# A change to a kernel

A Trainium2 kernel in Tile. Each change is traced through the code before it is run; then its result is given, and at the end why.

## The inputs

From the reference program:

~~~python
D_MODEL = 1024
BATCH = 1
SEQ = 512
DEPTH = 1
GRID_W = 64
N_HEADS = 8
HEAD_DIM = 64
ATTN_WIDTH = N_HEADS * HEAD_DIM
CONV_WIDTH = D_MODEL // 2
CONV_K = 3
WIN_ROWS_MAX = 8
WIN_COLS = 16
Q_COL_BLOCK = 16
KEY_COL_SPAN = 32
D_FF = 4 * D_MODEL
EPS = 1e-6
NEG_INF = -1e30
PROJ_SPLITS = [ATTN_WIDTH, ATTN_WIDTH, ATTN_WIDTH, CONV_WIDTH, CONV_WIDTH, CONV_WIDTH, D_MODEL]
PROJ_WIDTH = 3 * ATTN_WIDTH + 3 * CONV_WIDTH + 2 * D_MODEL
DEPTH_2 = 2
N_A_LAYERS = DEPTH_2 // 2
N_B_LAYERS = DEPTH_2 - N_A_LAYERS
D_FF_2 = 2816
RMS_EPS = 1e-6
RWKV_HEAD = 64
RWKV_HEADS = D_MODEL // RWKV_HEAD
DECAY_LORA = 64
AAA_LORA = 64
GATE_LORA = 128
GN_EPS = 64e-5
ATT_HEAD = 64
Q_HEADS = D_MODEL // ATT_HEAD
KV_HEADS = 4
GROUP = Q_HEADS // KV_HEADS
WINDOW = 128
BLOCK = 128
KV_WIDTH = KV_HEADS * ATT_HEAD
MASK_VALUE = -1e30
_drawn_inputs = setup_inputs
def setup_inputs(seed=0):
    out = dict(first_inputs(seed))
    for name, value in second_inputs(seed + 1).items():
        if name != "x":
            out[name + "_2"] = value
    return out
def setup_inputs(seed=0):
    import zlib
    import numpy as np
    out = dict(_drawn_inputs(seed))
    spreads = {}
    factors = {'q_norm_g': 8.0,
     'k_norm_g': 8.0,
     'rwkv_w1_2': 8.0,
     'rwkv_w2_2': 8.0,
     'rwkv_gn_b_2': 3.492,
     'attn_b_q_2': 8.0}
    for name, (base, spread) in spreads.items():
        noise = np.random.default_rng([zlib.crc32(name.encode()), seed]).standard_normal(out[name].shape)
        drawn = base * np.exp(spread * noise) if base else spread * noise
        out[name] = __import__('jax').numpy.asarray(drawn.astype(out[name].dtype))
    for name, factor in factors.items():
        out[name] = (out[name] * factor).astype(out[name].dtype)
    return out
~~~

## The kernel

This version passes the check below. Parts that the changes do not touch are left out, as marked.

~~~python
import bisect
import heapq
import math
from contextlib import ExitStack
import numpy as np
import concourse.bass as bass
import concourse.tile as tile
from concourse import mybir
from concourse._compat import with_exitstack
F32 = mybir.dt.float32
F32R = mybir.dt.float32r
I32 = mybir.dt.int32
AF = mybir.ActivationFunctionType
ALU = mybir.AluOpType
AX = mybir.AxisListType
PSUM = bass.MemoryType.PSUM
P = 128
T = 512
D = 1024
DC = D // P
# ... lines 21 to 26 stand in the diff
BANKS = {"m": 4, "t": 4}
URGENT = {"task": 1000, "gn_task": 1000, "run": 1000}
_VEC = {}
def _vec_layout():
    col = 0
    for name, n in [
        ("norm1_g", 8), ("norm2_g", 8), ("norm_g", 96), ("conv_w", 12), ("qk_g", 2), ("mu", 48),
        ("a0", 8), ("k_k", 8), ("k_a", 8), ("r_k", 8), ("gn_g", 8), ("gn_b", 8), ("kv_norm_g", 8),
        ("b_k", 2), ("b_q", 8), ("b_o", 8),
    ]:
        _VEC[name] = col
        col += n
    return col
NVEC = _vec_layout()
C_ID, C_ONES, C_BONES, C_UBLK, C_MA, C_SWA, C_SEL = 0, 128, 256, 384, 512, 640, 896
NCST = C_SEL + 1
R_BV, R_SINK = 0, 256
NROW = R_SINK + 16
class _Lane:
    def __init__(self):
        self.s, self.e = [], []
    def place(self, ready, dur):
        s, e = self.s, self.e
        i, t = bisect.bisect_right(e, ready), ready
        if i < len(s) and s[i] <= t:
            t, i = e[i], i + 1
        first, begin = i, t
        while i < len(s) and s[i] - t < dur:
            dur -= s[i] - t
            t, i = e[i], i + 1
        t += dur
        end = t
        if i > first or (first > 0 and e[first - 1] >= begin):
            if first > 0 and e[first - 1] >= begin:
                first -= 1
                begin = s[first]
            end = max(t, e[i - 1])
        s[first:i] = [begin]
        e[first:i] = [end]
        return t
class _Emit:
    SLACK = 1.1
    RINGS = {"wr": 3, "wh": 5, "wl": 5}
    def __init__(self):
        self.now, self.q, self.n, self.inside = 0.0, [], 0, False
        self.seq, self.begun = {}, set()
        self.last = self.hot = 0.0
        self.lanes = {k: _Lane() for k in ("act", "vt", "gp", "hw", "dma")}
        self.w, self.r, self.slot, self.ring, self.banks = {}, {}, {}, {}, {k: [] for k in BANKS}
# ... lines 76 to 81 stand in the diff
        name = ap.tensor.name
        width = ap.ap[0][0]
        if ap.space == bass.MemoryType.DRAM or width < 512:
            return [name]
        c0 = ap.offset % width
        c1 = c0 + sum((n - 1) * s for s, n in ap.ap[1:])
        return [(name, i) for i in range(c0 * 2 // width, c1 * 2 // width + 1)]
    def ready(self, aps):
        return max((self.w.get(k, 0.0) for ap in aps for k in self.keys(ap)), default=0.0)
    def avail(self, aps):
        return max((self.slot.get(ap.tensor.name, 0.0) if ap.space == PSUM else self.ready([ap]) for ap in aps), default=0.0)
    def new(self, ap, tag):
        name, t = ap.tensor.name, 0.0
        if tag in self.RINGS:
            ring = self.ring.setdefault(tag, [])
            if len(ring) >= self.RINGS[tag]:
                t = self.r.get(ring[-self.RINGS[tag]], 0.0)
            ring.append(name)
        elif tag in BANKS:
            banks = self.banks[tag]
            if len(banks) == BANKS[tag]:
                old = min(banks, key=lambda n: self.r.get(n, 1e9))
                t = self.r.get(old, 0.0)
                banks.remove(old)
            banks.append(name)
        elif tag == "a" and self.slots is not None and self.slots:
            t = heapq.heappop(self.slots)
        self.slot[name] = t
        for k in self.keys(ap):
            self.w[k] = t
    def free(self, tiles, n):
        if self.slots is not None:
            for t in [self.r.get(ap.tensor.name, 0.0) for ap in tiles] + [self.now] * n:
                heapq.heappush(self.slots, t)
    def gate(self, outs, t):
        return max([t] + [self.seq.get(ap.tensor.tag, 0.0) for ap in outs if self.is_new(ap)])
    @staticmethod
    def is_dram(ap):
        return ap.space == bass.MemoryType.DRAM
    def is_new(self, ap):
        return not self.is_dram(ap) and ap.tensor.name not in self.begun
    def begin(self, outs, t):
        for ap in outs:
            if self.is_new(ap):
                self.begun.add(ap.tensor.name)
                self.seq[ap.tensor.tag] = max(self.seq.get(ap.tensor.tag, 0.0), t)
    def done(self, outs, aps, t, lat):
        for ap in aps:
            n = ap.tensor.name
            self.r[n] = max(self.r.get(n, 0.0), t)
        for ap in outs:
            for k in self.keys(ap):
                self.w[k] = max(self.w.get(k, 0.0), t + lat) if self.is_dram(ap) else t + lat
    def op(self, eng, name, outs, ins):
        n = 1
        for d in (ins[0] if name == "tensor_reduce" else outs[0]).shape[1:]:
            n *= d
        small = sum(ap.shape[-1] == 1 for ap in ins[1:] if len(ap.shape) == 2)
        if eng == "act":
            dur = (0.05 if ins[0].space == PSUM else 0.094) + n / 1200.0 + 0.093 * small
        elif eng == "gp":
            dur = 0.14 + n * (0.0021 if name == "tensor_tensor" else 0.0002 if name == "memset" else 0.0035)
        else:
            fast = name == "memset" or (name in ("tensor_scalar", "tensor_copy") and ins[0].space != PSUM)
            dur = 0.07 + n / (1920.0 if fast else 960.0) + 0.06 * (small > 0)
        ready = self.gate(outs, self.ready(outs + ins))
        t = self.lanes[eng].place(ready, dur)
        if self.urgent:
            t = min(t, ready + dur + 0.2)
        self.begin(outs, t - dur)
        self.done(outs, outs + ins, t, 0.1)
    def dma(self, out, in_):
        n = 4
        for d in out.shape:
            n *= d
        t = self.lanes["hw"].place(self.gate([out], self.ready([in_] if self.is_dram(out) else [out, in_])), 0.46)
        self.begin([out], t - 0.46)
        t = self.lanes["dma"].place(t + 0.6, n / 340e3 + 0.05)
        self.done([out], [out, in_], t, 1.4)
    def tile_time(self, out, lhsT, dur):
        rows, cols = (ap.ap[0][1] for ap in (lhsT, out))
        shape = (64 if rows == 64 else 32 if rows <= 32 else 128, 64 if cols == 64 else 32 if cols <= 32 else 128)
        pos = (lhsT.offset // lhsT.ap[0][0], out.offset // out.ap[0][0])
        if shape != self.shape:
            dur += 0.09
        elif pos != self.pos:
            dur *= 0.5
        self.shape, self.pos = shape, pos
        return dur
    def pe(self, out, ins, dur):
        start = max(self.now, self.avail([out] + ins))
        if start > self.last + 2.0:
            self.hot = start
# ... lines 175 to 188 stand in the diff
            wait = next(gen)
        except StopIteration:
            handle["done"] = True
            return
        finally:
            self.urgent = 0
        if isinstance(wait, float):
# ... lines 196 to 207 stand in the diff
                self._one()
            elif t <= self.now:
                break
            elif self.step():
                pass
# ... lines 213 to 220 stand in the diff
        while not cond():
            if (self.q and self.q[0][0] <= self.now) or not self.step(not self.q):
                self._one()
        self.inside = False
    def step(self, force=False):
        if self.back is None or self.stepping:
            return False
        if self.want is not None:
            ok = self.want() if callable(self.want) else (force or self.avail(self.want) <= self.now)
            if not ok:
                return False
        self.stepping, inside, self.inside = True, self.inside, False
        try:
            self.want = next(self.back)
        except StopIteration:
            self.back = self.want = None
        finally:
            self.stepping, self.inside = False, inside
        return True
    def run(self, gen):
        for want in gen:
            if callable(want):
                self.until(want)
            else:
                self.need(*want)
class _Engine:
    def __init__(self, em, tc, eng, name):
        self.em, self.tc, self.eng, self.name = em, tc, eng, name
    def __getattr__(self, op):
        fn = getattr(self.eng, op)
        def call(*args, **kw):
            named = [("out" if i == 0 else "in", v) for i, v in enumerate(args)] + list(kw.items())
            aps = [(k, v) for k, v in named if isinstance(v, bass.AP)]
            outs = [v for k, v in aps if k in ("out", "accum_out")]
            ins = [v for k, v in aps if k not in ("out", "accum_out")]
            if op == "dma_start":
                self.em.dma(outs[0], ins[0])
            else:
                self.em.op(self.name, op, outs, ins)
            if not self.em.urgent or op == "dma_start":
                return fn(*args, **kw)
            with self.tc.high_priority(offset=self.em.urgent):
# ... lines 263 to 265 left out
def tile_net(ctx: ExitStack, tc: tile.TileContext, a: dict, out: bass.AP, dbg=None, stop=None):
    nc = tc.nc
    dbg = dbg or {}
    cpool = ctx.enter_context(tc.tile_pool(name="cpool", bufs=1))
    apool = ctx.enter_context(tc.tile_pool(name="apool", bufs=NA))
    wpool = ctx.enter_context(tc.tile_pool(name="wpool", bufs=5))
    spool = ctx.enter_context(tc.tile_pool(name="spool", bufs=24))
    hpool = ctx.enter_context(tc.tile_pool(name="hpool", bufs=8))
    psum = ctx.enter_context(tc.tile_pool(name="psum", bufs=1, space=PSUM))
    dram = ctx.enter_context(tc.tile_pool(name="dram", bufs=1, space=bass.MemoryType.DRAM))
    uid = [0]
    def nm(s):
        uid[0] += 1
        return f"{s}{uid[0]}"
    live, peak = [0], [0]
    def A(dt=F32):
        live[0] += 1
        peak[0] = max(peak[0], live[0])
        t_ = apool.tile([P, T], dt, tag="a", name=nm("a"))
        em.new(t_, "a")
        return t_
    def free(*tiles, n=0):
        live[0] -= len(tiles) + n
        em.free(tiles, n)
    def room(n):
        return live[0] + n <= NA - KEEP
    def S():
        return spool.tile([P, 64], F32, tag="s", name=nm("s"))
    def H():
        return HX()[:, 0:256]
    def HX():
        return hpool.tile([P, 260], F32, tag="h", name=nm("h"))
    def PS(side=None):
        tag = "t" if (em.inside if side is None else side) else "m"
        t_ = psum.tile([P, T], F32, tag=tag, name=nm(tag), bufs=BANKS[tag])
        em.new(t_, tag)
        return t_
    def dump(name, ap):
        if name in dbg:
            dma(out=dbg[name], in_=ap)
    em = _Emit()
    vt, gp, act = _Engine(em, tc, nc.vector, "vt"), _Engine(em, tc, nc.gpsimd, "gp"), _Engine(em, tc, nc.scalar, "act")
    dma = _Engine(em, tc, nc.sync, "sync").dma_start
    MUL, ADD, SUB, MAX = ALU.mult, ALU.add, ALU.subtract, ALU.max
    HALF = (slice(0, 256), slice(256, 512))
    FULL = slice(0, 512)
    cst = cpool.tile([P, NCST], F32, name="cst")
    vec = cpool.tile([P, NVEC], F32, name="vec")
    row = cpool.tile([P, NROW], F32, name="row")
    ident = cst[:, C_ID : C_ID + 128]
    ones = cst[:, C_ONES : C_ONES + 128]
    onecol = cst[:, C_ONES : C_ONES + 1]
    bones = cst[:, C_BONES : C_BONES + 128]
    ublk = cst[:, C_UBLK : C_UBLK + 128]
    mA = cst[:, C_MA : C_MA + 128]
    swam = cst[:, C_SWA : C_SWA + 256]
    def V(name, i=0):
        c = _VEC[name] + i
        return vec[:, c : c + 1]
    def mm(out_, lhsT, rhs, start=True, stop=True):
        nc.tensor.matmul(out_, lhsT=lhsT, rhs=rhs, start=start, stop=stop)
        n = 1
# ... lines 328 to 342 stand in the diff
        if scale is None:
            act.activation(out=out_, in_=in_, func=AF.Copy)
        else:
            act.activation(out=out_, in_=in_, func=AF.Copy, scale=scale)
    def wload(src, n, rows=P, eng=None):
        raw = wpool.tile([P, 1024], F32, tag="wr", name=nm("wr"), bufs=3)
        hi = wpool.tile([P, 1024], F32R, tag="wh", name=nm("wh"))
        lo = wpool.tile([P, 1024], F32R, tag="wl", name=nm("wl"))
        for t_, tag in ((raw, "wr"), (hi, "wh"), (lo, "wl")):
            em.new(t_, tag)
        dma(out=raw[:rows, :n], in_=src)
        copy(hi[:rows, :n], raw[:rows, :n])
        tt(eng or vt, lo[:rows, :n], raw[:rows, :n], hi[:rows, :n].bitcast(F32), SUB)
        return hi, lo
    def split_into(pair, src, cols=FULL, scale=None, eng=None):
        hi, lo = pair[0][:, cols], pair[1][:, cols]
        copy(hi, src, scale)
        if scale is None:
            tt(eng or vt, lo, src, hi.bitcast(F32), SUB)
        else:
            vt.scalar_tensor_tensor(out=lo, in0=src, scalar=scale, in1=hi.bitcast(F32), op0=MUL, op1=SUB)
    def pair():
        return A(F32R), A(F32R)
    def split(src, scale=None, eng=None):
        pr = pair()
        split_into(pr, src, FULL, scale, eng)
        return pr
    def gemm(ps, w, n, ks, xs, cols=FULL, first=None, last=None, eng=None):
        first, last = ks[0] if first is None else first, ks[1] - 1 if last is None else last
        hi, lo = wload(w[n, :, ks[0] * 128 : ks[1] * 128], (ks[1] - ks[0]) * 128, eng=eng)
        for k in range(*ks):
            sl = slice((k - ks[0]) * 128, (k - ks[0] + 1) * 128)
            em.need(ps[:, cols], hi[:, sl], lo[:, sl], xs[k][0][:, cols], xs[k][1][:, cols])
            mm3(ps[:, cols], hi[:, sl], lo[:, sl], xs[k][0][:, cols], xs[k][1][:, cols], k == first, k == last)
    def gemm_head(w, ns, xs, ready):
        pss = [PS() for _ in ns]
        ws = [wload(w[n], 1024) for n in ns]
        for hf in range(2):
            em.until(lambda: ready(hf))
            cols = HALF[hf]
            for k in range(DC):
                sl = slice(k * 128, (k + 1) * 128)
# ... lines 385 to 389 left out
        per = 1024 // ncol
# ... lines 391 to 402 left out
    def rsqrt_(y, v, tmp):
        vt.tensor_scalar(out=y.bitcast(I32), in0=v.bitcast(I32), scalar1=1, scalar2=None, op0=ALU.logical_shift_right)
        vt.tensor_scalar(out=y.bitcast(I32), in0=y.bitcast(I32), scalar1=-1.0, scalar2=float(0x5F3759DF), op0=MUL, op1=ADD)
        for _ in range(3):
# ... lines 407 to 409 left out
    class Stat:
# ... lines 411 to 415 left out
        def add(self, src, cols=FULL, eng=None):
            hs = [hf for hf in range(2) if cols in (FULL, HALF[hf])]
            if self.first[hs[0]]:
                act.activation(out=self.acc[:, cols], in_=src, func=AF.Square)
                for hf in hs:
                    self.first[hf] = False
            else:
                q = A()
                act.activation(out=q[:, cols], in_=src, func=AF.Square)
                tt(eng or gp, self.acc[:, cols], self.acc[:, cols], q[:, cols], ADD)
                free(q)
        def task(self, hf, bcast=True):
            b = slice(2 * hf, 2 * hf + 2)
            yield (self.acc[:, HALF[hf]],)
            ps = PS()
            for j in (2 * hf, 2 * hf + 1):
                mm(ps[:, j : j + 1], self.acc[:, j * 128 : (j + 1) * 128], onecol)
            y, v, t_ = self.s[:, 0:4][:, b], self.s[:, 4:8][:, b], self.s[:, 8:12][:, b]
            if self.pre is None:
                vt.tensor_scalar(out=v, in0=ps[:, b], scalar1=1.0 / D, scalar2=self.eps, op0=MUL, op1=ADD)
            else:
                pre = self.pre[:, b]
                vt.scalar_tensor_tensor(out=v, in0=ps[:, b], scalar=1.0 / D, in1=pre, op0=MUL, op1=MUL)
                tt(vt, v, v, pre, MUL)
                vt.tensor_scalar(out=v, in0=v, scalar1=self.eps, scalar2=None, op0=ADD)
            rsqrt_(y, v, t_)
            if self.pre is not None or self.post is not None:
                vt.scalar_tensor_tensor(out=y, in0=y, scalar=1.0 if self.post is None else self.post,
                                        in1=ones[:, 0:2] if self.pre is None else self.pre[:, b], op0=MUL, op1=MUL)
            if bcast:
                d = H()
                tt(vt, d.rearrange("p (j t) -> p j t", j=2), ident.unsqueeze(1).broadcast_to([P, 2, 128]),
                   y.unsqueeze(2).broadcast_to([P, 2, 128]), MUL)
                yield (d,)
                ps = PS()
                mm(ps[:, 0:256], ones, d)
                if self.rb is None:
                    self.rb = A()
                copy(self.rb[:, HALF[hf]], ps[:, 0:256])
            self.ready[hf] = True
        def all(self):
            return self.ready[0] and self.ready[1]
    def when(cond, fn):
        def g():
            while not cond():
                yield 0.25
            fn()
        return em.spawn(g())
    def attention(units, depth):
        state = {"next": 0, "busy": 0}
        def run(u):
            yield from u()
            state["busy"] -= 1
        while state["next"] < len(units) or state["busy"]:
            while state["busy"] < depth and state["next"] < len(units):
                em.spawn(run(units[state["next"]]))
                state["next"] += 1
                state["busy"] += 1
            yield 0.1
    t_ = H()
    gp.memset(t_, 0.0)
    copy(t_[:, 0:1], t_[:, 0:1])
    ps = PS()
    for _ in range(WARM):
        mm(ps[:, 0:256], t_[:, 0:128], t_)
    x, xs, wq = [], [], {}
    for c in range(DC):
        x.append(A())
        dma(out=x[c], in_=a["x"][:, c * T : (c + 1) * T])
        if c == 0:
            dma(out=vec, in_=a["vec"])
        for k, n in {0: ((0, 1), (1, 1)), 2: ((2, 2),), 4: ((4, 2),)}.get(c, ()):
            hi, lo = wload(a["w_qkv"][0][:, k * 512 : (k + n) * 512], n * 512)
            for i in range(n):
                wq[k + i] = (hi[:, i * 512 : (i + 1) * 512], lo[:, i * 512 : (i + 1) * 512])
# ... lines 491 to 496 stand in the diff
        st.add(x[c], eng=vt if c % 2 else gp)
    for hf in range(2):
        em.spawn(st.task(hf))
    y1, y1s = st.y, []
    def squared():
        t_ = S()
        tt(vt, t_[:, 0:4], y1, y1, MUL)
        y1s.append(t_)
    when(st.all, squared)
    def qk_part(part, pss):
        raw, ss = [], S()
        for j in range(4):
            sq = A()
            act.activation(out=sq, in_=pss[j], func=AF.Square)
            r = A()
            vt.tensor_copy(r, pss[j])
            raw.append(r)
            vt.tensor_reduce(out=ss[:, 8 * j : 8 * j + 8], in_=sq.rearrange("p (h d) -> p h d", h=8), axis=AX.X, op=ADD)
        while not y1s:
            yield 0.25
        s2 = S()
        f, tmp, v = s2[:, 0:32], s2[:, 32:64], ss[:, 0:32]
        v3, f3 = (t_.rearrange("p (j h) -> p j h", j=4) for t_ in (v, f))
        tt(vt, v3, v3, y1s[0][:, 0:4].unsqueeze(2).broadcast_to([P, 4, 8]), MUL)
        vt.tensor_scalar(out=v, in0=v, scalar1=1.0 / 64, scalar2=1e-6, op0=MUL, op1=ADD)
        rsqrt_(f, v, tmp)
        vt.scalar_tensor_tensor(out=f3, in0=f3, scalar=0.125 if part == 0 else 1.0,
                                in1=y1.unsqueeze(2).broadcast_to([P, 4, 8]), op0=MUL, op1=MUL)
        for j in range(4):
            t3 = raw[j].rearrange("p (h d) -> p h d", h=8)
            tt(vt, t3, t3, f[:, 8 * j : 8 * j + 8].unsqueeze(2).broadcast_to([P, 8, 64]), MUL)
        for c in range(4):
            ps = PS()
            yield (ps, *raw)
            for j in range(4):
                transpose(ps[:, j * 128 : (j + 1) * 128], raw[j][:, c * 128 : (c + 1) * 128])
            t_ = A()
            copy(t_, ps, V("qk_g", part))
            qkT[part].append(t_)
    qkT = [[], []]
    hs = []
    for part in range(2):
        pss = [PS() for _ in range(4)]
# ... lines 540 to 542 left out
    pss = [PS() for _ in range(4)]
    gemm_n(pss, a["w_qkv"][2], xs)
    em.until(st.all)
    rb = st.rb
    vN = []
    for j in range(4):
        t_ = A()
        copy(t_, pss[j], y1[:, j : j + 1])
# ... lines 551 to 553 left out
        t_ = A()
# ... lines 555 to 557 left out
    em.until(lambda: all(h_["done"] for h_ in hs))
# ... lines 559 to 563 left out
    def na_unit(hp, j):
        HE = [(e, slice(64 * e, 64 * e + 64)) for e in range(2)]
        def unit():
# ... lines 567 to 573 left out
            for e, pr in HE:
                mm(pss[e][:, 0:256], qs[pr, :], ks[pr, :])
# ... lines 576 to 584 left out
            yield tuple(s2)
# ... lines 586 to 590 left out
            copy(pT, pt)
# ... lines 592 to 595 left out
            for kc in range(2):
                for e, pr in HE:
                    hd = 2 * hp + e
                    mm(po[pr, j * 128 : (j + 1) * 128], vg[G0[j] + 2 * kc][:, hd * 64 : hd * 64 + 64],
# ... lines 600 to 606 left out
    with tc.tile_pool(name="bpool", bufs=4) as bias_p:
# ... lines 608 to 610 left out
        for i in range(4):
# ... lines 612 to 620 left out
            copy(cv, z, w1)
# ... lines 622 to 633 left out
        em.until(lambda: att["done"])
# ... lines 635 to 654 left out
        t_ = A()
        tt(gp, natural(t_), rows_first(sg[0]), rows_first(sg[1]), ADD)
        mg.append(split(t_, eng=gp))
    h = []
    for c in range(DC):
        t_ = A()
        dma(out=t_, in_=a["x_nat"][:, c * T : (c + 1) * T])
        h.append(t_)
    class Entry:
        def __init__(self, gname=None, gidx=0):
            self.gname, self.gidx = gname, gidx
            self.xs = [pair() for _ in range(DC)] if gname else None
            self.st = Stat()
            self.n = [0, 0]
        def add(self, c, cols=FULL):
            if self.xs:
                split_into(self.xs[c], h[c][:, cols], cols, V(self.gname, self.gidx + c))
            self.st.add(h[c][:, cols], cols)
            for hf in range(2):
                if cols in (FULL, HALF[hf]):
                    self.n[hf] += 1
                    if self.n[hf] == DC:
                        em.spawn(self.st.task(hf))
# ... lines 678 to 680 left out
    for n in range(DC - 3):
# ... lines 682 to 684 left out
        en.add(n)
    ws = [wload(a["w_o"][n], 1024) for n in range(DC - 3, DC)]
    pss = [PS() for _ in ws]
    for hf in range(2):
        cols = HALF[hf]
        for n, ps, (hi, lo) in zip(range(DC - 3, DC), pss, ws):
# ... lines 691 to 694 left out
            en.add(n, cols)
# ... lines 696 to 700 left out
    def fetch_half(d, hf):
        hs = []
        for n in range(0, DC, 2):
            t_ = A()
            dma(out=t_.rearrange("p (c t) -> p c t", c=2), in_=d[n : n + 2, :, HALF[hf]].rearrange("c p t -> p c t"))
            hs += [t_[:, HW], t_[:, 256:512]]
        return hs
    class Half:
        def __init__(self, st, hf, gidx):
            self.st, self.hf, self.gidx, self.xs = st, hf, gidx, []
        def add(self, c, src):
            x_ = A(F32R)
            self.xs.append((x_[:, HW], x_[:, 256:512]))
            split_into(self.xs[c], src, HW, V("norm_g", self.gidx + c))
            self.st.add(src, HALF[self.hf])
            if self.full():
                em.spawn(self.st.task(self.hf))
        def full(self):
            return len(self.xs) == DC
    def ffn_half(layer, i, v, so, end):
        hf, st = v.hf, v.st
# ... lines 722 to 725 left out
        for gi, (lo_, hi_) in enumerate(groups):
            hid, ws = {}, []
            def hidden(j, ps):
                def fn():
                    live[0] -= 1
                    s_, x_ = H(), A(F32R)
                    tt(vt, s_, ps[:, HW], st.rb[:, HALF[hf]], MUL)
# ... lines 733 to 737 left out
            for j in range(lo_, hi_):
                yield lambda: all(w_["done"] for w_ in ws[:-1])
                ps = PS(False)
                for g in range(2):
                    hi, lo = wload(w_in[22 * g + j], 1024)
                    p_ = ps[:, HALF[g]]
# ... lines 744 to 752 left out
            for n in range(DC):
# ... lines 754 to 760 left out
                if gi == 0:
# ... lines 762 to 764 left out
                    o.append(tiles[-1][:, HALF[n % 2]])
                    copy(o[n], ps[:, HW])
                else:
                    tt(vt, o[n], ps[:, HW], o[n], ADD)
                if gi == 2:
                    so.add(o[n], HALF[hf], eng=vt)
# ... lines 771 to 774 left out
    def post_half(hf, o, hs, so, gidx, on_h):
        hs = hs()
        yield from so.task(hf)
        for c in range(DC):
            tt(gp if c % 4 == 3 else vt, o[c], o[c], so.rb[:, HALF[hf]], MUL)
# ... lines 780 to 785 left out
    for gi in range(4):
# ... lines 787 to 801 left out
        if gi == 0:
            em.until(en.st.all)
# ... lines 804 to 809 left out
        def mlp_out(n, ps, cols):
# ... lines 811 to 813 left out
            if gi == 3:
                for hf in range(2):
                    if cols in (FULL, HALF[hf]):
                        hv0[hf].add(n, h[n][:, HALF[hf]])
                        spill(hs0[n, :, HALF[hf]], h[n][:, HALF[hf]])
# ... lines 819 to 823 left out
        if gi == 3:
            ws = [wload(a["w_mlp_out"][n, :, ks[0] * 128 : ks[1] * 128], 1024) for n in range(nf, DC)]
            pss = [PS() for _ in ws]
            for hf in range(2):
                cols = HALF[hf]
# ... lines 829 to 833 left out
    def post_norm(hf, o, so, gidx, on_h):
        yield from so.task(hf)
        cols = HALF[hf]
        for c in range(DC):
            oc = o[c] if o[c].shape[1] == 256 else o[c][:, cols]
# ... lines 839 to 844 left out
    class Finish:
# ... lines 846 to 849 left out
        def turn(self):
            for j in range(4):
                while not self.en.full(j // 2):
                    yield 0.25
                for c in range(2):
# ... lines 855 to 859 left out
                    copy(self.h_t[j, c], ps)
        def group(self, lo_, hi_, hid, halves):
# ... lines 862 to 867 left out
            if hi_ == 22:
# ... lines 869 to 871 left out
                y, self.pre, self.small = self.en.st.y, S(), [S() for _ in range(4)]
# ... lines 873 to 880 left out
        def product(self, js, c, ks, x_of):
# ... lines 882 to 899 left out
            for j in js:
                for k in range(ends, ks[1]):
                    step(k, j)
                if ks[0] == 0:
                    self.o[j, c] = A()
                    copy(self.o[j, c], pss[j])
# ... lines 906 to 933 left out
    def ffn(layer, i, en, on_h=None):
        nonlocal h
        g0 = 48 * layer + (0 if i == 0 else 32)
        final = on_h is None
# ... lines 938 to 943 left out
        for lo_, hi_ in GROUPS:
            hid, waits = {}, []
            def hidden(j, pg, pu):
# ... lines 947 to 952 left out
                def fn():
# ... lines 954 to 959 left out
                    else:
                        for hf in range(2):
                            split_into(halves[hf][j], s_[:, HALF[hf]], slice(0, 256), eng=gp)
# ... lines 963 to 972 left out
            for j in js:
                if j >= 3:
                    em.until(lambda: all(w_["done"] for w_ in waits))
# ... lines 976 to 984 left out
            if lo_ == 0:
                for n in range(DC):
# ... lines 987 to 989 left out
                    copy(o[n], ps)
                continue
            for hf in range(1 if hi_ < 22 else 2):
                for n in range(DC):
# ... lines 994 to 996 left out
                    tt(vt, o[n][:, HALF[hf]], ps[:, 0:256], o[n][:, HALF[hf]], ADD)
                    if hi_ == 22:
                        so.add(o[n][:, HALF[hf]], HALF[hf], eng=vt)
# ... lines 1000 to 1002 left out
    def on_h3(c, cols):
        nonlocal en_kv
        if en_kv is None:
            en_kv = Entry("kv_norm_g")
        en_kv.add(c, cols)
# ... lines 1008 to 1012 left out
        t_ = A()
# ... lines 1014 to 1016 left out
        t_ = A()
# ... lines 1018 to 1020 left out
    def rwkv(on_h):
        nonlocal h
        live[0] = 8 + 8 + 2
        em.slots = [em.now] * (NA - live[0])
        st, so0, st_r = hv0[0].st, Stat(pre=hv0[0].st.y, post=0.5), Stat()
        hs_r = [None, None]
        def end0(hf):
            def post(o):
                def on_h(c, src):
                    st_r.add(src, HALF[hf])
# ... lines 1031 to 1035 left out
                while not room(4 - KEEP):
# ... lines 1037 to 1063 left out
        def norm_task(hf):
            cols = HALF[hf]
            while not st_r.ready[hf]:
# ... lines 1067 to 1070 left out
            for c in range(DC):
                while not room(1 - KEEP):
# ... lines 1073 to 1080 left out
                if hf == 0:
                    copy(d[:, 0:1], u[:, 0:1], -1.0)
# ... lines 1083 to 1091 left out
        def mix_task():
            for hf, i in MIXED:
                for c in range(DC):
                    while made[0] >= used[0] + AHEAD or (hf, c) not in ud or not room(MARGIN[0]):
# ... lines 1096 to 1099 left out
        for hf in range(2):
            em.spawn(norm_task(hf))
        em.spawn(mix_task())
        def take(hf, i, k):
            em.until(lambda: len(mixed[hf, i]) > k)
# ... lines 1105 to 1119 left out
        def lora_w(name, idx):
            ws = load_raw(a[name], 1024)
            ms = []
            for i, w_ in enumerate(ws):
                m_ = A()
                w4, m4 = (t_.rearrange("p (k i m) -> p k i m", k=4, i=len(idx)) for t_ in (w_, m_))
                for x, id_ in enumerate(idx):
                    c = _VEC["mu"] + 8 * id_ + 4 * i
                    mu = vec[:, c : c + 4].unsqueeze(2).broadcast_to([P, 4, 128 // len(idx)])
# ... lines 1129 to 1131 left out
        def lora1(hf, ws, ms):
            ps = PS()
            for k in range(DC):
                em.until(lambda: (hf, k) in ud)
                for i, t_ in enumerate((ws, ms)):
                    w_, x_ = t_[k // 4][:, (k % 4) * 128 : (k % 4 + 1) * 128], ud[hf, k][:, HALF[i]]
                    em.need(ps[:, HW], w_, x_)
                    mm(ps[:, HW], w_, x_, k == 0 and i == 0, k == DC - 1 and i == 1)
# ... lines 1140 to 1142 left out
        def keys(hf):
            st_ = kst[hf] = {"ss": None, "n": 0}
            def square(n, sq):
                yield (sq,)
                if st_["ss"] is None:
                    st_["ss"] = PS()
                for jj in range(2):
                    c = 16 * jj + 2 * n
                    mm(st_["ss"][:, c : c + 2], sq[:, jj * 128 : (jj + 1) * 128], bones[:, 0:128:64])
# ... lines 1152 to 1154 left out
            def norm(ps):
# ... lines 1156 to 1159 left out
                for n in range(0, DC, 2):
                    if n % 4 == 0:
                        fb = [A(), A()]
                        for jj in range(2):
                            c = 16 * jj + 2 * n
                            copy(fb[jj].rearrange("p (h d) -> p h d", d=64), f[:, c : c + 8].unsqueeze(2).broadcast_to([P, 8, 64]))
                    yield tuple(fb)
# ... lines 1167 to 1174 left out
                    for i in range(2):
                        kk = H()
                        vt.scalar_tensor_tensor(out=kk, in0=k_[:, HALF[i]], scalar=V("k_k", n + i), in1=pf[:, HALF[i]], op0=MUL, op1=MUL)
# ... lines 1178 to 1181 left out
            def fin(n, ps):
                if n % 2 == 0:
                    kt[hf, n // 2] = A()
                t_, sq = kt[hf, n // 2][:, HALF[n % 2]], H()
                copy(t_, ps[:, HW])
# ... lines 1187 to 1190 left out
        def values(hf):
            vs = []
            def turn(q, ts):
                for jj in range(2):
                    yield tuple(ts)
# ... lines 1196 to 1199 left out
                    copy(v_, ps)
# ... lines 1201 to 1204 left out
            def fin(n, ps):
                if n % 2 == 0:
                    vs.append(A())
                t_ = vs[-1][:, HALF[n % 2]]
                copy(t_, ps[:, HW])
# ... lines 1210 to 1213 left out
        def receptance(hf):
            def fin(n, ps):
                t_ = H()
                copy(t_, ps[:, HW])
# ... lines 1218 to 1221 left out
        def decay_task(hf, ps):
# ... lines 1223 to 1226 left out
            for q in range(2):
                w2 = A()
                dma(out=w2[0:65, :], in_=a["w2"][:, q * 512 : (q + 1) * 512])
                for jj in range(2):
                    p2 = PS()
                    yield (p2, mid, w2)
                    mm(p2, mid[0:65, jj * 128 : (jj + 1) * 128], w2[0:65, :])
# ... lines 1234 to 1237 left out
                    for c in range(4):
                        mm(pl[:, c * 128 : (c + 1) * 128], sig[:, c * 128 : (c + 1) * 128], ublk)
                    t_ = A()
                    copy(t_, pl)
# ... lines 1242 to 1246 left out
        def load_raw(src, n, rows=slice(0, P)):
            ts = [A() for _ in range(0, n, 512)]
# ... lines 1249 to 1251 left out
        def lora2(hf, w, rows, mid, done_):
            ws = load_raw(a[w], 1024, rows)
            for n in range(DC):
# ... lines 1255 to 1257 left out
                mm(p2[:, HW], w_, mid[rows, :])
                done_(n, p2)
            free(*ws)
        def a_task(hf, ps):
            x_ = A()
            mid = x_[:, HW]
            copy(mid[64:128, :], ps[64:128, HW])
# ... lines 1265 to 1271 left out
        def g_task(hf, ps):
# ... lines 1273 to 1275 left out
            def fin(n, p2):
                t_ = H()
                copy(t_, p2[:, HW])
# ... lines 1279 to 1292 left out
        def prep(q, j):
# ... lines 1294 to 1318 left out
            for c in range(2):
                bk, cg = A(), 2 * j + c
                b4 = bk.rearrange("p (q f) -> p q f", q=4)
                for e in range(2):
# ... lines 1323 to 1328 left out
                    copy(e4[pr, :, 0:1], tv(kk, pr, c, 0, 1))
# ... lines 1330 to 1335 left out
                for p in range(4):
                    for e in range(2):
                        pr = slice(64 * e, 64 * e + 64)
                        mm(pas[e][:, p * 128 : (p + 1) * 128], bk[pr, p * 128 : (p + 1) * 128], E[q, e, cg][pr, p * 128 : (p + 1) * 128])
                for e in range(2):
# ... lines 1341 to 1343 left out
                    copy(f4[pr, c], p4[pr, :, 0:64])
                    tt(vt, rb4[pr, c], p4[pr, :, 64:128], mA[pr, 64:128].unsqueeze(1).broadcast_to([64, 4, 64]), MUL)
                    tt(vt, ee.rearrange("p (q f) -> p q f", q=4)[qr], p4[qr], mA[qr].unsqueeze(1).broadcast_to([64, 4, 128]), MUL)
# ... lines 1347 to 1350 left out
                copy(BKN[q, cg], pn)
# ... lines 1352 to 1368 left out
        def bonus(q, j, rk):
            while not flags.get(("v", j // 2, q)):
# ... lines 1371 to 1375 left out
            mm(pbn, bones, rk)
# ... lines 1377 to 1379 left out
        def inverse(j):
# ... lines 1381 to 1389 left out
            for i in range(31):
# ... lines 1391 to 1395 left out
                tt(gp, o, X4[:, 0:r, i : i + 1].broadcast_to(sh), A4[:, i : i + 1, i + 1 : 32].broadcast_to(sh), MUL)
# ... lines 1397 to 1412 left out
            for q in range(2):
# ... lines 1414 to 1417 left out
                for u, e, cs in UE:
                    mm(pt[RA[e], cs], t8[RA[e], u, 0:32], ident[RA[e], RA[e]])
                t11 = H()
                for e in range(2):
                    copy(t11[RA[e], :], pt[RA[e], 0:256])
                pg = PS()
                yield (pg, t11)
                for u, e, cs in UE:
                    mm(pg[RB[e], cs], f[RA[e], u * 64 + 32 : u * 64 + 64], t11[RA[e], cs])
                g_ = H()
                for e in range(2):
                    copy(g_[RB[e], :], pg[RB[e], 0:256])
                pw = PS()
                yield (pw, g_)
                for u, e, cs in UE:
                    mm(pw[RA[e], cs], g_[RB[e], cs], t8[RB[e], u, 32:64])
                for e in range(2):
                    copy(t8[RA[e], :, 32:64], pw[RA[e], 0:256].rearrange("p (u i) -> p u i", u=8))
# ... lines 1436 to 1438 left out
        def prep_task():
            for n in range(8):
                j, q = n // 2, n % 2
                hf = j // 2
                while not all(flags.get(n_) for n_ in (("k", hf, q), ("lg", hf), ("a", hf), ("r", hf, q))):
                    yield 0.3
                while n >= prepped[0] + 2 or not room(12):
# ... lines 1446 to 1449 left out
        def gn_task(q, j, py):
            while ("g", j // 2) not in flags:
# ... lines 1452 to 1455 left out
            for e in range(2):
                copy(y4[:, :, e, :], py[e].rearrange("p (q d) -> p q d", q=4))
# ... lines 1458 to 1462 left out
            tt(vt, y3, y3, mean.unsqueeze(2).broadcast_to([P, 8, 64]), SUB)
# ... lines 1464 to 1468 left out
            tt(vt, y3, y3, f.unsqueeze(2).broadcast_to([P, 8, 64]), MUL)
# ... lines 1470 to 1481 left out
            for pp in range(2):
# ... lines 1483 to 1487 left out
                copy(hi, src)
# ... lines 1489 to 1492 left out
        def scan_task(q):
# ... lines 1494 to 1499 left out
            for c in range(8):
                j, par = c // 2, c % 2
                while (q, j) not in TT or not flags.get(("v", j // 2, q)):
# ... lines 1503 to 1515 left out
                for p in range(4):
                    for e in range(2):
                        mm(pr_[64 * e : 64 * e + 64, p * 64 : p * 64 + 64], ee[e][:, p * 128 : p * 128 + 64], sv4[:, p, e, :])
                rr = H()
                copy(rr, pr_[:, 0:256])
                pu = PS()
                yield (pu, rr, TT[q, j])
                for p in range(4):
                    for e in range(2):
                        hr = slice(64 * e, 64 * e + 64)
                        mm(pu[hr, p * 64 : p * 64 + 64], TT[q, j][hr, (par * 4 + p) * 64 : (par * 4 + p + 1) * 64],
                           rr[hr, p * 64 : p * 64 + 64])
                for e in range(2):
                    hr = slice(64 * e, 64 * e + 64)
                    if e:
                        copy(uv4[hr, :, e, :], pu[hr, 0:256].rearrange("p (q d) -> p q d", q=4))
# ... lines 1532 to 1538 left out
                if c < 7:
                    psn = PS()
                    for p in range(4):
                        for e in range(2):
                            mm(psn[64 * e : 64 * e + 64, p * 64 : p * 64 + 64], bkn[:, p * 128 + 64 * e : p * 128 + 64 * e + 64],
                               uv4[:, p, e, :])
                    stt = H()
                    if snat is None:
                        copy(stt, psn[:, 0:256])
# ... lines 1548 to 1552 left out
                    for e in range(2):
                        hr = slice(64 * e, 64 * e + 64)
                        tt(vt, sn4[hr, :, e, :], st3[hr], pc3[hr].broadcast_to([64, 4, 64]), MUL)
                    free(bkn)
                    snat = H()
                    tt(gp, snat.rearrange("p (q d) -> p q d", q=4), st3, pc3.broadcast_to([P, 4, 64]), MUL)
                def yo(e, p):
                    return py[e][par * 64 : par * 64 + 64, p * 64 : p * 64 + 64]
                for p in range(4):
                    for e in range(2):
                        mm(yo(e, p), ee[e][:, p * 128 + 64 : p * 128 + 128], sv4[:, p, e, :], p == 0, False)
                for p in range(4):
                    for e in range(2):
                        hr = slice(64 * e, 64 * e + 64)
                        mm(yo(e, p), ARB[q, j][hr, (par * 4 + p) * 64 : (par * 4 + p + 1) * 64], uv4[hr, p, e, :], False, p == 3)
# ... lines 1568 to 1577 left out
        def post(hf, o, hs, so):
            yield from so.task(hf)
            for c in range(DC):
                tt(gp if c % 4 == 3 else vt, o[c], o[c], so.rb[:, HALF[hf]], MUL)
                vt.scalar_tensor_tensor(out=hs[c], in0=o[c], scalar=V("norm_g", 24 + c), in1=hs[c], op0=MUL, op1=ADD)
                dma(out=hs1[c, :, HALF[hf]], in_=hs[c])
                hv[hf].add(c, hs[c])
# ... lines 1585 to 1587 left out
        def w_o(hf):
# ... lines 1589 to 1594 left out
            xz = [tuple(t_[:, (k % 2) * 256 : (k % 2 + 1) * 256] for t_ in zq[hf, k // 2]) for k in range(DC)]
            o, hs = [], fetch_half(hsp, hf)
            for n in range(DC):
# ... lines 1598 to 1605 left out
                o.append(t_[:, HALF[n % 2]])
                copy(o[n], ps[:, HW])
                so.add(o[n], HALF[hf], eng=vt)
            free(*(zq[hf, k][i] for k in range(4) for i in range(2)))
            em.spawn(post(hf, o, hs, so))
        def end1(hf):
            def post_(o):
                while "last" not in flags:
                    yield 0.25
                def hs():
                    for n in range(DC):
                        dma(out=h[n][:, HALF[hf]], in_=hs1[n, :, HALF[hf]])
                    return [h[n][:, HALF[hf]] for n in range(DC)]
                yield from post_half(hf, o, hs, hv[3], 40, lambda c, src: on_h(c, HALF[hf]))
# ... lines 1620 to 1626 left out
        em.back = background()
        em.step()
        lw = {}
        for hf, i in ORDER:
# ... lines 1631 to 1648 left out
        em.until(lambda: min(done["z"]) >= 3 and len(hv) > 0)
        em.run(w_o(1))
        em.until(lambda: hv[1].full())
        em.until(lambda: em.back is None)
        em.slots = None
        h = [A() for _ in range(DC)]
        flags["last"] = True
        em.run(ffn_half(0, 1, hv[1], hv[3], end1(1)))
    with tc.tile_pool(name="ipool", bufs=1) as ipool:
        rwkv(on_h3)
    if stop == "rwkv":
        em.until(lambda: not em.q)
        return
    kvpool = ctx.enter_context(tc.tile_pool(name="kvpool", bufs=1))
    em.until(lambda: en_kv is not None and en_kv.full(0))
# ... lines 1664 to 1672 left out
    vss = [PS(True) for _ in range(4)]
    gemm_n(vss, a["w_kv"], en_kv.xs, ncol=256)
    em.until(en_kv.st.all)
    kd, vsh = [], []
    for n in range(2):
        t_ = A()
        tt(vt, t_, pss[n], en_kv.st.rb, MUL)
        act.activation(out=t_, in_=t_, func=AF.Identity, bias=V("b_k", n))
        for e in range(2):
# ... lines 1682 to 1684 left out
            kd.append(tuple(kvpool.tile([P, T], F32R, name=nm("kd")) for _ in range(2)))
            split_into(kd[-1], d)
    for j in range(4):
        t_ = kvpool.tile([P, 256], F32, name=nm("vsh"))
# ... lines 1689 to 1692 left out
    def on_h4(c, cols):
        nonlocal en_a
        if en_a is None:
            en_a = Entry("norm_g", 48 + 16)
        en_a.add(c, cols)
    ffn(1, 0, en, on_h4)
    em.until(lambda: en_a is not None and en_a.full(0))
# ... lines 1700 to 1704 left out
    zs = [pair() for _ in range(DC)]
    HP = (slice(0, 64), slice(64, 128))
    def q_out(n, ps):
        def fn():
# ... lines 1709 to 1712 left out
            for e in range(2):
                hi = qts[n][e][HP[e], :]
                copy(hi, t_[HP[e], :])
# ... lines 1716 to 1720 left out
    def sw_unit(n, j):
        g = n // 2
        k0, nk, m0 = (0, 128, 128) if j == 0 else ((j - 1) * 128, 256, 0)
        def unit():
            while not q_ready[n]:
# ... lines 1726 to 1730 left out
            for e in range(2):
                for i in range(2):
                    mm(ps[:, e * 256 : e * 256 + nk], qs[e], ks[i], i == 0, i == 1)
# ... lines 1734 to 1742 left out
            yield tuple(s2)
# ... lines 1744 to 1749 left out
            copy(pT[:, 0 : 2 * nk], pt[:, 0 : 2 * nk])
# ... lines 1751 to 1755 left out
            for kc in range(nc_):
                for e in range(2):
                    i = e * nc_ + kc
                    mm(po[HP[e], jj * 128 : (jj + 1) * 128], vsh[k0 // 128 + kc][:, g * 64 : g * 64 + 64],
# ... lines 1760 to 1762 left out
            if so_t[n, hf][1] == 2:
                split_into(zs[n], po[:, 0:256], HALF[hf])
# ... lines 1765 to 1767 left out
    em.until(lambda: all(w_["done"] for w_ in ws))
# ... lines 1769 to 1773 left out
    em.until(lambda: att0["done"])
    att1 = em.spawn(attention([sw_unit(n, j) for n in range(DC) for j in range(2, 4)], 3))
    o = [A() for _ in range(DC)]
    so = Stat()
    en = Entry("norm_g", 48 + 32)
    for hf in range(2):
        if hf == 1:
            em.until(lambda: att1["done"])
        cols = HALF[hf]
        for n in range(DC):
# ... lines 1784 to 1786 left out
            so.add(o[n][:, cols], cols, eng=vt)
        em.spawn(post_norm(hf, o, so, 48 + 24, en.add))
    ffn(1, 1, en)
    em.until(lambda: not em.q)
def _consts():
    c = np.zeros((P, NCST), np.float32)
# ... lines 1793 to 1819 left out
def _wt(w):
    k, n = w.shape
    return np.ascontiguousarray(w.reshape(k // 128, 128, n // 128, 128).transpose(2, 1, 0, 3).reshape(n // 128, 128, k))
def _wn(w, ncol=512):
    k, n = w.shape
# ... lines 1825 to 1827 left out
def pack(inp):
# ... lines 1829 to 1834 left out
    def put(name, arr):
        c = _cols(arr)
        vec[:, _VEC[name] : _VEC[name] + c.shape[1]] = c
# ... lines 1838 to 1854 left out
    w["cst"] = _consts()
    w["row"] = np.ascontiguousarray(np.broadcast_to(
        np.concatenate([g["b_kv_2"][256:], g["attn_sinks_2"][0]])[None], (P, NROW)))
    w["last_g"] = np.ascontiguousarray(np.broadcast_to(g["norm_g_2"].reshape(-1, D)[-1:], (P, D)))
# ... lines 1859 to 1888 left out
def kernel(**inputs):
# ... lines 1890 to 1894 left out
    arrays, aps = {}, {}
    for name, arr in packed.items():
        arrays[f"in_{name}_dram"] = arr
        aps[name] = nc.dram_tensor(f"in_{name}_dram", arr.shape, F32, kind="ExternalInput").ap()
    out = nc.dram_tensor("out_0_dram", (P, DC * T), F32, kind="ExternalOutput").ap()
    with _tile.TileContext(nc) as tc:
        tile_net(tc, aps, out)
    r = _run(nc, [arrays], core_ids=[0])
    return unpack(r.results[0]["out_0_dram"])
~~~

## The check

Each version is built for the chip and then run in the instruction-level simulator with its race detector on. The run must end, and the outputs must be finite and agree with the reference within bounds. A version can fail by a data race, a semaphore race, a deadlock, NaN or inf, wrong values, a read of memory that it has not written, or a refusal by the build. The simulator fills memory that was never written with NaN and refuses most reads of bytes that still belong to an earlier tile. Tile gives a tile its slot at its first write; tiles of one tag take their slots in the order in which the code first writes them, while other ready work may be reordered; a deadlock over slots is found when the kernel is built.

## Change 1, to the kernel above

~~~diff
--- before.py
+++ after.py
@@ -21,6 +21,7 @@
 NEG = -1e30
 NA = 58
 WARM = 6
+WARMED = 40.0
 KEEP = 3
 SLACKS = {"gn_task": 6.0, "prep": 2.5, "scan_task": 2.0}
 GROUPS = ((0, 7), (7, 15), (15, 22))
@@ -76,6 +77,7 @@
         self.slots = None
         self.urgent = 0
         self.shape, self.pos = (128, 128), (0, 0)
+        self.filler, self.bank, self.opened = None, None, set()
         self.back, self.want, self.stepping = None, None, False
     @staticmethod
     def keys(ap):
@@ -175,14 +177,22 @@
         if start < self.hot + 3.0:
             dur *= 2
         self.now = self.last = start + dur
+        self.opened.add((out.tensor.name, out.offset))
         self.done([out], ins, self.now, 0.25)
+    def fill(self, ap, until):
+        ap = ap if ap is not None else self.bank
+        if self.filler is None or ap is None or self.now < WARMED:
+            return
+        while until - self.now > 0.25 and self.slot.get(ap.tensor.name, 0.0) <= self.now:
+            self.filler(ap, (ap.tensor.name, ap.offset) not in self.opened)
     def spawn(self, gen):
         handle = {"done": False}
         self.n += 1
-        heapq.heappush(self.q, (self.now, self.n, gen, handle))
+        heapq.heappush(self.q, (self.now, self.n, gen, handle, None))
         return handle
     def _one(self):
-        due, _, gen, handle = heapq.heappop(self.q)
+        due, _, gen, handle, bank = heapq.heappop(self.q)
+        self.fill(bank, due)
         self.now = max(self.now, due)
         self.urgent = URGENT.get(gen.__name__, 0)
         try:
@@ -196,12 +206,16 @@
             due = self.now + wait
         else:
             due = max(self.now, self.avail(wait) + (SLACKS.get(gen.__name__, self.SLACK) if isinstance(wait, tuple) else 0.0))
+        bank = None
+        if isinstance(wait, tuple):
+            bank = next((ap for ap in wait if ap.space == PSUM and len(ap.shape) == 2), None)
         self.n += 1
-        heapq.heappush(self.q, (due, self.n, gen, handle))
+        heapq.heappush(self.q, (due, self.n, gen, handle, bank))
     def need(self, *aps):
         if self.inside:
             return
         self.inside = True
+        self.bank = aps[0] if aps[0].space == PSUM else None
         while True:
             t = self.avail(aps)
             if self.q and self.q[0][0] <= self.now:
@@ -213,8 +227,9 @@
             elif self.q and self.q[0][0] <= t:
                 self._one()
             else:
+                self.fill(None, t)
                 break
-        self.inside = False
+        self.inside, self.bank = False, None
     def until(self, cond):
         assert not self.inside
         self.inside = True
@@ -328,15 +343,20 @@
         for d in rhs.shape[1:]:
             n *= d
         m = lhsT.shape[-1]
-        dur = 0.0025 + (max(n, 2 * m if m > 64 else m) if rhs.dtype == F32R else n * 4) / 2400.0
+        dur = 0.0134 * (1 if rhs.dtype == F32R else 2) + (max(n, 2 * m if m > 64 else m) if rhs.dtype == F32R else n * 4) / 2400.0
         em.pe(out_, [lhsT, rhs], em.tile_time(out_, lhsT, dur))
+    def zero_product(out_, start):
+        n = min(128, out_.shape[-1])
+        mm(out_[:, 0:n], cst[:, C_SEL : C_SEL + 1].broadcast_to([P, out_.shape[0]]), ones[:, 0:n], start, start)
+        if start:
+            em.opened.discard((out_.tensor.name, out_.offset))
     def mm3(ps, sh, sl, mh, ml, start, stop):
         mm(ps, sh, mh, start, False)
         mm(ps, sh, ml, False, False)
         mm(ps, sl, mh, False, stop)
     def transpose(out_, in_):
         nc.tensor.transpose(out_, in_, ident[: in_.shape[0], : in_.shape[0]])
-        em.pe(out_, [in_], em.tile_time(out_, in_, 0.11))
+        em.pe(out_, [in_], em.tile_time(out_, in_, 0.22))
     def tt(eng, out_, in0, in1, op):
         eng.tensor_tensor(out=out_, in0=in0, in1=in1, op=op)
     def copy(out_, in_, scale=None):
@@ -491,6 +511,7 @@
         if c == 0:
             xs.append(split(x[0], V("norm1_g", 0)))
     dma(out=cst, in_=a["cst"])
+    em.filler = zero_product
     xs += [split(x[c], V("norm1_g", c)) for c in range(1, DC)]
     st = Stat()
     for c in range(DC):
~~~

### Trace

**Step 1. The hunks.**
- `WARMED = 40.0`: a threshold on the emitter's model clock.
- `_Emit.__init__`: new fields `filler`, `bank`, `opened`.
- `pe`: records `(out.tensor.name, out.offset)` in `opened`. New `fill` calls `filler` until a given time.
- `spawn`, `_one`: the heap tuple gains a fifth entry, a PSUM AP taken from the last tuple a task yielded.
- `need`: sets `self.bank` to `aps[0]` when it is in PSUM; fills before `break`; clears it at the end.
- `mm`, `transpose`: the model durations grow. New `zero_product` emits a matmul over columns 0:128 of a PSUM AP.
- Main body: `em.filler = zero_product` after the DMA of `cst`.

**Step 2. Heap and names.** Every printed push carries five fields, and `_one` unpacks five. The tie-break `n` is unique, so an AP is never compared. `self.q[0][0]` is still the due time. `self.bank` starts as None. This closes.

**Step 3. Operand legality.** `cst[:, C_SEL : C_SEL + 1].broadcast_to([P, out_.shape[0]])` is an fp32 stationary operand with a zero free step, at most 128 columns. The moving operand is `ones[:, 0:n]`, n ≤ 128, fp32. The output is PSUM, 128 fp32 columns inside one 2 KiB bank. Column 896 is inside `NCST = 897`. Both operands come from `cst`, whose `dma(out=cst, in_=a["cst"])` precedes `em.filler = zero_product`. No filler is emitted before its bytes have a writer.

**Step 4. Is column 896 zero?** `c = np.zeros((P, NCST), np.float32)` starts it at zero; the lines that fill `_consts` are left out. Printed code reads C_SEL nowhere else. The name `zero_product` supposes zeros, and nothing printed contradicts that.

**Step 5. Can `fill` loop without end?** Each filler advances `now` by at least 0.0268 + 128·4/2400 = 0.24 µs before halving in `tile_time`. A tile in a bank not yet read can get slot time 1e9, but `self.slot.get(...) <= self.now` then keeps its own bank unfilled. The loop ends once `until - now <= 0.25`.

**Step 6. Slot order.** Does an early filler take a slot out of turn? In `_one` the fill happens just before `next(gen)`, with no other task between, so a task's fresh tile is first written only slightly earlier than its own matmul would write it. In `need`, the main code's bank is usually tag "m" while side tasks use "t". Background work can use "m", but it waits on `all(w_["done"] for w_ in ws[:-1])`, holding about two tiles. With four "m" banks, no cycle follows from the printed lines. The changed durations reorder emission, yet the same slot accounting in `new` still guides it.

**Step 7. Filler into a fresh accumulation.** `gemm`, first k: `need(ps[:, cols], ...)`; the key is absent, so start is true. Zeros land in 0:128, and `opened.discard` removes the key. The real matmul then has start true and overwrites. Middle k: the key is present, so start is false, columns 0:128 have their bits set by the first matmul, and zero is added. Last k: the same. For `HALF[1]` the offset is 256, so the key is separate; a start-true filler there clears half 0's bits but not its finished data. The weight-split phase is sound.

**Step 8. `gn_task` and `py`.** Suppose a wait names `py[0]`. In `yo`, start is true only for p == 0, and later p overwrite with the bit clear, then add. Right after these products the columns they write have their bits set on the partitions they write. By the bits, a start-false filler adds zero there. With no later start in that bank, no value is lost by the written-bits.

**Step 9. Banks filled by several start-true groups.** The test `(ap.tensor.name, ap.offset) not in self.opened` tells whether the first address was ever opened; it does not tell whether its bits are still set. The Trainium skill's PSUM page states that a `first_mm` matmul clears the bits of the whole 2 KiB bank over the quadrants it writes, leaving data, and that a matmul without it overwrites where the bit is clear. So a bank holding finished columns 0:128 and then a second start-true group elsewhere is unsafe for a start-false filler.

Which banks live that way across a yield? `na_unit` writes `po[pr, j * 128 : (j + 1) * 128]`, so four units j = 0..3 appear to share one bank, each with its own accumulation over `kc`. By hand, if the wait before these products names `po`:
- j = 0: key absent; a filler writes zeros with start; then the unit's matmuls open offset 0 and set bits in 0:128.
- j = 1: key (po, 0) present; by the bits a filler adds zero to set bits. The unit's start-true matmuls at 128:256, on partitions 0-63 and 64-127, clear all four quadrants' bits, including those of 0:128.
- j = 2: key still present, start false; bits of 0:128 are clear, so by the bits the filler overwrites unit j = 0's finished output with zeros.
- j = 3: the same.

Tile orders the write, so no race is raised; by the bits the values are lost.

**Step 10. Is that wait present?** The lines that allocate and wait on `po` (592 to 595) are left out. Neighbouring waits put the output bank first with its operands: `yield (pu, rr, TT[q, j])`, `yield (pg, t11)`, `yield (p2, mid, w2)`. `pT` is copied just before, so some wait on it is expected. A wait that names only `pT` would give bank None and leave the output alone. This remains unproved on the page.

**Step 11. Is the gap reached?** By the neighbourhood stage the clock has passed 24·4·3 = 288 full-width F32R matmuls at about 0.227 µs, near 65 µs, above `WARMED`. A tuple wait has a slack of 1.1 µs, and `_one` is called from `until` with a future due time whenever no other work is due. Gaps above 0.25 µs are plausible over the many units.

**Step 12. The sliding-window bank.** `po[HP[e], jj * 128 : ...]` has jj 0 and 1 only, as `so_t[n, hf][1] == 2` suggests. With jj = 0 first, the filler before jj = 1 still meets set bits. With jj = 1 first, key (po, 0) is absent and the start-true filler lands in columns not yet produced. No loss in either order.

**Step 13. Transposed banks.** `yield (ps, *raw)` precedes the four transposes; the bank is fresh and the filler is overwritten. Afterwards no printed wait names that `ps`. This closes.

**Step 14. Weighing.** Names, legality, termination and simple accumulations hold. The exposed place is the four-group bank in `na_unit`: `opened` outlives the bits that a later start clears, and a start-false filler would zero columns 0:128. It depends on an unseen wait, though the surrounding pattern points towards it. Finite wrong values are the likeliest failure; a pass is possible if the wait omits `po`.

Verdict before the run: it gives wrong values (chance of passing: 42 in 100).

### Result

The version passed the check.

## Why change 1 passed

A near version was refused by the build:

~~~text
ValueError: Not enough space for pool "kvpool" with 20 kb per partition, max_allocated=0 in MemoryType.SB. There was 18.03125 kb per partition left
  Pool allocated at kernel.py:1683
  line 1922, in kernel: tile_net(tc, aps, out)
~~~

From that version to this one:

~~~diff
--- before.py
+++ after.py
@@ -22,4 +22,5 @@
 NA = 58
 WARM = 6
+WARMED = 40.0
 KEEP = 3
 SLACKS = {"gn_task": 6.0, "prep": 2.5, "scan_task": 2.0}
@@ -181,5 +182,5 @@
     def fill(self, ap, until):
         ap = ap if ap is not None else self.bank
-        if self.filler is None or ap is None:
+        if self.filler is None or ap is None or self.now < WARMED:
             return
         while until - self.now > 0.25 and self.slot.get(ap.tensor.name, 0.0) <= self.now:
@@ -327,5 +328,4 @@
     vec = cpool.tile([P, NVEC], F32, name="vec")
     row = cpool.tile([P, NROW], F32, name="row")
-    zeros = cpool.tile([P, 512], F32R, name="zeros")
     ident = cst[:, C_ID : C_ID + 128]
     ones = cst[:, C_ONES : C_ONES + 128]
@@ -347,6 +347,8 @@
         em.pe(out_, [lhsT, rhs], em.tile_time(out_, lhsT, dur))
     def zero_product(out_, start):
-        n = out_.shape[-1]
-        mm(out_, zeros[:, 0 : out_.shape[0]], zeros[:, 0:n], start, False)
+        n = min(128, out_.shape[-1])
+        mm(out_[:, 0:n], cst[:, C_SEL : C_SEL + 1].broadcast_to([P, out_.shape[0]]), ones[:, 0:n], start, start)
+        if start:
+            em.opened.discard((out_.tensor.name, out_.offset))
     def mm3(ps, sh, sl, mh, ml, start, stop):
         mm(ps, sh, mh, start, False)
@@ -494,7 +496,4 @@
     gp.memset(t_, 0.0)
     copy(t_[:, 0:1], t_[:, 0:1])
-    for hf in range(2):
-        copy(zeros[:, HALF[hf]], t_)
-    em.filler = zero_product
     ps = PS()
     for _ in range(WARM):
@@ -513,4 +512,5 @@
             xs.append(split(x[0], V("norm1_g", 0)))
     dma(out=cst, in_=a["cst"])
+    em.filler = zero_product
     xs += [split(x[c], V("norm1_g", c)) for c in range(1, DC)]
     st = Stat()
~~~

The place where this change could most easily have broken is SBUF space. The near version kept the filler's operand in its own tile, `zeros = cpool.tile([P, 512], F32R, name="zeros")`: 512 × 4 = 2048 bytes, 2 KiB per partition, in a pool that stays open throughout. The message says `kvpool` needs 20 kb with 18.03125 kb left. Handing back 2 KiB gives 20.03125 kb, so the pool fits with 32 bytes to spare. The 20 kb agrees with the code: four pairs of [P, 512] `kd` tiles (16 KiB) and four [P, 256] `vsh` tiles (4 KiB).

The line that keeps it right is in `zero_product`: `cst[:, C_SEL : C_SEL + 1].broadcast_to([P, out_.shape[0]])`, with `ones[:, 0:n]` as the other operand. Both lie in the existing `cst`, so no tile is added. That the allocator must find the whole pool comes from the message.

On values: a start-true filler is undone for the bookkeeping by `em.opened.discard(...)`, and the first real matmul with start true overwrites its zeros. A start-false filler adds zero where the bits are set (the Trainium skill's PSUM page). That column `C_SEL` holds zeros is likely, not shown.

On a chip. No chip run of this version is shown, and a pass in the simulator leaves that open.

The trace in hindsight. Steps 5 and 14 went wrong. Step 5 gives a bank that was not yet read the slot time 1e9; in `new` that number is only the sort key, and `t = self.r.get(old, 0.0)` gives 0.0, so the slot test does not keep such a bank unfilled. The loop still ends, because each filler advances `now`. Step 9's rule is right as the PSUM page states it for the chip: there a start-false filler would zero columns 0:128 of a bank whose bits a later start cleared. Step 14 then leaned to a wait naming `po`, which step 10 had left unproved, on step 10's remark that "Neighbouring waits put the output bank first". Its examples do not match. In `pu = PS()` / `yield (pu, rr, TT[q, j])` the bank is taken just before the wait, and `pg` likewise; `po` would be a bank shared by four units. The wait that is printed in `na_unit`, `yield tuple(s2)`, does not name `po`. The printed lines supported a hazard only on condition, not a forecast of failure. The pass does not show which wait stands there, nor that a filler ever met that bank.

No step asked about space. Comparing printed tiles would have closed it: change 1 calls no `tile()` at all, so it adds no SBUF. The other arithmetic holds: 288 × 0.227 is about 65 µs, and 0.0268 + 0.2133 is 0.24 µs.

To carry over. When a change adds helper matmuls to a nearly full kernel, check whether their operand is a new resident tile or a slice of an existing one. A hazard on a shared PSUM bank carries a forecast only once the access that reaches that bank has been found.
